# Rescheduling attention outputs, output high parts, the first token-row turn and the second SSD row factor

A Trainium2 kernel in raw Bass, reviewed for correctness before it was run.

## The reference

~~~python
import math
import jax, jax.numpy as jnp
from jax import lax
import numpy as np
D_MODEL = 1024
BATCH = 1
SEQ = 512
DEPTH = 2
DEC_BATCH = 1
DEC_SEQ = 512
PAST_LEN = 128
N_META = 16
N_MIXERS = 2
N_ATTN_LAYERS = (DEPTH + 1) // 2
N_SSD_LAYERS = DEPTH // 2
EPS = 1e-6
MLA_HEADS = 16
QK_NOPE_DIM = 64
QK_ROPE_DIM = 32
QK_HEAD_DIM = QK_NOPE_DIM + QK_ROPE_DIM
V_HEAD_DIM = 64
Q_LORA_RANK = 384
KV_LORA_RANK = 256
ROPE_BASE = 10000.0
Q_BLOCK = 128
D_INNER = 2 * D_MODEL
SSD_HEAD_DIM = 64
SSD_HEADS = D_INNER // SSD_HEAD_DIM
SSD_GROUPS = 4
HEADS_PER_GROUP = SSD_HEADS // SSD_GROUPS
D_STATE = 128
D_CONV = 5
CONV_DIM = D_INNER + 2 * SSD_GROUPS * D_STATE
CHUNK = 128
META_PAD = CHUNK - N_META
FFN_HIDDEN = -(-8 * D_MODEL // (3 * 256)) * 256
kernel_name = 'hybrid_mla_ssd_encoder'
def rmsnorm(x, w):
    xf = x.astype(jnp.float32)
    y = xf * lax.rsqrt(jnp.mean(xf * xf, axis=-1, keepdims=True) + EPS) * w.astype(jnp.float32)
    return y.astype(x.dtype)
def apply_rope(x, pos):
    x_pass, x_rot = jnp.split(x, [QK_NOPE_DIM], axis=-1)
    half = QK_ROPE_DIM // 2
    inv_freq = ROPE_BASE ** (-jnp.arange(half, dtype=jnp.float32) / half)
    ang = pos[:, None] * inv_freq[None, :]
    cos = jnp.cos(ang)[None, :, None, :]
    sin = jnp.sin(ang)[None, :, None, :]
    xr = x_rot.astype(jnp.float32)
    x1, x2 = xr[..., :half], xr[..., half:]
    rot = jnp.concatenate([x1 * cos - x2 * sin, x1 * sin + x2 * cos], axis=-1)
    return jnp.concatenate([x_pass, rot.astype(x.dtype)], axis=-1)
def block_attention(q, k, v):
    b, L, H, dq = q.shape
    nb = -(-L // Q_BLOCK)
    pad = nb * Q_BLOCK - L
    qp = jnp.pad(q, ((0, 0), (0, pad), (0, 0), (0, 0)))
    qp = jnp.moveaxis(qp.reshape(b, nb, Q_BLOCK, H, dq), 1, 0)
    scale = 1.0 / math.sqrt(QK_HEAD_DIM)
    def one_block(qb):
        s = jnp.einsum('bqhd,bkhd->bhqk', qb, k, preferred_element_type=jnp.float32) * scale
        p = jax.nn.softmax(s, axis=-1)
        return jnp.einsum('bhqk,bkhd->bqhd', p.astype(v.dtype), v)
    out = lax.map(one_block, qp)
    out = jnp.moveaxis(out, 0, 1).reshape(b, nb * Q_BLOCK, H, V_HEAD_DIM)
    return out[:, :L]
def mla_mixer(u, w_in, q_norm, kv_norm, w_q_up, w_kv_up, q_head_norm, k_head_norm, w_out):
    b, L, _ = u.shape
    c_q, c_kv, k_rope = jnp.split(u @ w_in, [Q_LORA_RANK, Q_LORA_RANK + KV_LORA_RANK], axis=-1)
    q = (rmsnorm(c_q, q_norm) @ w_q_up).reshape(b, L, MLA_HEADS, QK_HEAD_DIM)
    kv = (rmsnorm(c_kv, kv_norm) @ w_kv_up).reshape(b, L, MLA_HEADS, QK_NOPE_DIM + V_HEAD_DIM)
    k_nope, v = jnp.split(kv, [QK_NOPE_DIM], axis=-1)
    k = jnp.concatenate(
        [k_nope, jnp.broadcast_to(k_rope[:, :, None, :], (b, L, MLA_HEADS, QK_ROPE_DIM))], axis=-1)
    q = rmsnorm(q, q_head_norm)
    k = rmsnorm(k, k_head_norm)
    pos = jnp.arange(L, dtype=jnp.float32)
    q = apply_rope(q, pos)
    k = apply_rope(k, pos)
    o = block_attention(q, k, v)
    return o.reshape(b, L, MLA_HEADS * V_HEAD_DIM) @ w_out
def depthwise_conv(x, w, bias):
    y = lax.conv_general_dilated(
        x, w[:, None, :].astype(x.dtype), window_strides=(1,),
        padding=[(D_CONV // 2, D_CONV // 2)],
        dimension_numbers=('NWC', 'WIO', 'NWC'), feature_group_count=x.shape[-1])
    return y + bias.astype(x.dtype)
def ssd_chunked(X, A, B, C):
    b, T = X.shape[0], X.shape[1]
    nc = T // CHUNK
    X = X.reshape(b, nc, CHUNK, SSD_GROUPS, HEADS_PER_GROUP, SSD_HEAD_DIM)
    A = A.reshape(b, nc, CHUNK, SSD_GROUPS, HEADS_PER_GROUP)
    B = B.reshape(b, nc, CHUNK, SSD_GROUPS, D_STATE)
    C = C.reshape(b, nc, CHUNK, SSD_GROUPS, D_STATE)
    a_cs = jnp.cumsum(A, axis=2)
    seg = a_cs[:, :, :, None] - a_cs[:, :, None, :]
    mask = jnp.tril(jnp.ones((CHUNK, CHUNK), dtype=bool))[:, :, None, None]
    l_mat = jnp.exp(jnp.where(mask, seg, -jnp.inf))
    y_diag = jnp.einsum('bclgn,bcsgn,bclsgj,bcsgjp->bclgjp', C, B, l_mat, X)
    decay_states = jnp.exp(a_cs[:, :, -1:] - a_cs)
    states = jnp.einsum('bclgn,bclgj,bclgjp->bcgjpn', B, decay_states, X)
    chunk_decay = jnp.exp(a_cs[:, :, -1])
    def step(carry, inp):
        st, dc = inp
        return carry * dc[..., None, None] + st, carry
    init = jnp.zeros((b, SSD_GROUPS, HEADS_PER_GROUP, SSD_HEAD_DIM, D_STATE), jnp.float32)
    _, prev = lax.scan(step, init, (jnp.moveaxis(states, 1, 0), jnp.moveaxis(chunk_decay, 1, 0)))
    prev = jnp.moveaxis(prev, 0, 1)
    y_off = jnp.einsum('bclgn,bcgjpn,bclgj->bclgjp', C, prev, jnp.exp(a_cs))
    return (y_diag + y_off).reshape(b, T, SSD_GROUPS, HEADS_PER_GROUP, SSD_HEAD_DIM)
def ssd_mixer(u, w_in, conv_w, conv_b, dt_bias, a_log, d_skip, norm_w, w_out):
    b, L, _ = u.shape
    z, xbc, dt_raw = jnp.split(u @ w_in, [D_INNER, D_INNER + CONV_DIM], axis=-1)
    xbc = jax.nn.silu(depthwise_conv(xbc, conv_w, conv_b))
    gn = SSD_GROUPS * D_STATE
    xs, bm, cm = jnp.split(xbc.astype(jnp.float32), [D_INNER, D_INNER + gn], axis=-1)
    xs = xs.reshape(b, L, SSD_GROUPS, HEADS_PER_GROUP, SSD_HEAD_DIM)
    bm = bm.reshape(b, L, SSD_GROUPS, D_STATE)
    cm = cm.reshape(b, L, SSD_GROUPS, D_STATE)
    dt = jax.nn.softplus(dt_raw.astype(jnp.float32).reshape(b, L, 2, SSD_GROUPS, HEADS_PER_GROUP)
                         + dt_bias.astype(jnp.float32).reshape(2, SSD_GROUPS, HEADS_PER_GROUP))
    a = -jnp.exp(a_log.astype(jnp.float32)).reshape(2, SSD_GROUPS, HEADS_PER_GROUP)
    def pad_front(t):
        return jnp.pad(t, ((0, 0), (META_PAD, 0)) + ((0, 0),) * (t.ndim - 2))
    xs_p, b_p, c_p, dt_p = pad_front(xs), pad_front(bm), pad_front(cm), pad_front(dt)
    def direction(d, reverse):
        fl = (lambda t: jnp.flip(t, axis=1)) if reverse else (lambda t: t)
        dt_d = fl(dt_p[:, :, d])
        y_d = ssd_chunked(fl(xs_p) * dt_d[..., None], dt_d * a[d], fl(b_p), fl(c_p))
        return fl(y_d)
    y = direction(0, False) + direction(1, True)
    y = y[:, META_PAD:] + d_skip.astype(jnp.float32).reshape(SSD_GROUPS, HEADS_PER_GROUP)[..., None] * xs
    y = y.reshape(b, L, D_INNER) * jax.nn.silu(z.astype(jnp.float32))
    y = rmsnorm(y, norm_w).astype(u.dtype)
    return y @ w_out
def swiglu(u, w_gate, w_up, w_down):
    return (jax.nn.silu(u @ w_gate) * (u @ w_up)) @ w_down
def encode(x, meta_tokens, mix_norm, ffn_norm, attn_p, ssd_p, ffn_p, final_norm):
    b = x.shape[0]
    meta = jnp.broadcast_to(meta_tokens.astype(x.dtype)[None], (b, N_META, D_MODEL))
    h = jnp.concatenate([meta, x], axis=1)
    ia, ib = 0, 0
    for layer in range(DEPTH):
        u = rmsnorm(h, mix_norm[layer])
        if layer % N_MIXERS == 0:
            h = h + mla_mixer(u, *[p[ia] for p in attn_p])
            ia += 1
        else:
            h = h + ssd_mixer(u, *[p[ib] for p in ssd_p])
            ib += 1
        u = rmsnorm(h, ffn_norm[layer])
        h = h + swiglu(u, *[p[layer] for p in ffn_p])
    h = rmsnorm(h, final_norm)
    return h[:, N_META:]
def setup_inputs(seed: int = 0) -> dict:
    key = jax.random.key(seed)
    ks = iter(jax.random.split(key, 40))
    def nrm(shape, scale):
        return jax.random.normal(next(ks), shape, jnp.float32) * scale
    def gain(shape):
        return 1.0 + nrm(shape, 0.02)
    out_scale = (2.0 * DEPTH) ** -0.5
    na, ns = N_ATTN_LAYERS, N_SSD_LAYERS
    dt0 = jnp.exp(jax.random.uniform(next(ks), (ns, 2, SSD_HEADS), jnp.float32,
                                     math.log(1e-3), math.log(1e-1)))
    dt_bias = dt0 + jnp.log(-jnp.expm1(-dt0))
    a_log = jnp.log(jax.random.uniform(next(ks), (ns, 2, SSD_HEADS), jnp.float32, 1.0, 16.0))
    return {
        'x_prompt': nrm((BATCH, SEQ, D_MODEL), 1.0),
        'x_sample': nrm((DEC_BATCH, DEC_SEQ, D_MODEL), 1.0),
        'meta_tokens': nrm((N_META, D_MODEL), 1.0),
        'mix_norm': gain((DEPTH, D_MODEL)),
        'ffn_norm': gain((DEPTH, D_MODEL)),
        'mla_w_in': nrm((na, D_MODEL, Q_LORA_RANK + KV_LORA_RANK + QK_ROPE_DIM), D_MODEL ** -0.5),
        'mla_q_norm': gain((na, Q_LORA_RANK)),
        'mla_kv_norm': gain((na, KV_LORA_RANK)),
        'mla_w_q_up': nrm((na, Q_LORA_RANK, MLA_HEADS * QK_HEAD_DIM), Q_LORA_RANK ** -0.5),
        'mla_w_kv_up': nrm((na, KV_LORA_RANK, MLA_HEADS * (QK_NOPE_DIM + V_HEAD_DIM)), KV_LORA_RANK ** -0.5),
        'mla_q_head_norm': gain((na, QK_HEAD_DIM)),
        'mla_k_head_norm': gain((na, QK_HEAD_DIM)),
        'mla_w_out': nrm((na, MLA_HEADS * V_HEAD_DIM, D_MODEL), (MLA_HEADS * V_HEAD_DIM) ** -0.5 * out_scale),
        'ssd_w_in': nrm((ns, D_MODEL, 2 * D_INNER + 2 * SSD_GROUPS * D_STATE + 2 * SSD_HEADS), D_MODEL ** -0.5),
        'ssd_conv_w': nrm((ns, D_CONV, CONV_DIM), D_CONV ** -0.5),
        'ssd_conv_b': nrm((ns, CONV_DIM), 0.01),
        'ssd_dt_bias': dt_bias,
        'ssd_a_log': a_log,
        'ssd_d': gain((ns, SSD_HEADS)),
        'ssd_norm': gain((ns, D_INNER)),
        'ssd_w_out': nrm((ns, D_INNER, D_MODEL), D_INNER ** -0.5 * out_scale),
        'ffn_w_gate': nrm((DEPTH, D_MODEL, FFN_HIDDEN), D_MODEL ** -0.5),
        'ffn_w_up': nrm((DEPTH, D_MODEL, FFN_HIDDEN), D_MODEL ** -0.5),
        'ffn_w_down': nrm((DEPTH, FFN_HIDDEN, D_MODEL), FFN_HIDDEN ** -0.5 * out_scale),
        'final_norm': gain((D_MODEL,)),
    }
def reference(x_prompt, x_sample, meta_tokens, mix_norm, ffn_norm,
              mla_w_in, mla_q_norm, mla_kv_norm, mla_w_q_up, mla_w_kv_up,
              mla_q_head_norm, mla_k_head_norm, mla_w_out,
              ssd_w_in, ssd_conv_w, ssd_conv_b, ssd_dt_bias, ssd_a_log, ssd_d, ssd_norm, ssd_w_out,
              ffn_w_gate, ffn_w_up, ffn_w_down, final_norm):
    attn_p = (mla_w_in, mla_q_norm, mla_kv_norm, mla_w_q_up, mla_w_kv_up,
              mla_q_head_norm, mla_k_head_norm, mla_w_out)
    ssd_p = (ssd_w_in, ssd_conv_w, ssd_conv_b, ssd_dt_bias, ssd_a_log, ssd_d, ssd_norm, ssd_w_out)
    ffn_p = (ffn_w_gate, ffn_w_up, ffn_w_down)
    y_prompt = encode(x_prompt, meta_tokens, mix_norm, ffn_norm, attn_p, ssd_p, ffn_p, final_norm)
    y_sample = encode(x_sample, meta_tokens, mix_norm, ffn_norm, attn_p, ssd_p, ffn_p, final_norm)
    return (y_prompt, y_sample)
_drawn_inputs = setup_inputs
def setup_inputs(seed=0):
    import zlib
    import numpy as np
    out = dict(_drawn_inputs(seed))
    spreads = {}
    factors = {'mix_norm': 4.183,
     'ffn_norm': 4.657,
     'mla_q_norm': 8.0,
     'mla_kv_norm': 8.0,
     'mla_q_head_norm': 8.0,
     'mla_k_head_norm': 8.0,
     'ssd_conv_b': 49.212,
     'ssd_d': 64.0,
     'ssd_norm': 44.849,
     'final_norm': 8.132}
    for name, (base, spread) in spreads.items():
        noise = np.random.default_rng([zlib.crc32(name.encode()), seed]).standard_normal(out[name].shape)
        drawn = base * np.exp(spread * noise) if base else spread * noise
        out[name] = __import__('jax').numpy.asarray(drawn.astype(out[name].dtype))
    for name, factor in factors.items():
        out[name] = (out[name] * factor).astype(out[name].dtype)
    return out
~~~

## The kernel before

This version passed the check below.

Parts that the change does not touch are left out, as marked.

~~~python
import math
from contextlib import ExitStack, contextmanager
import numpy as np
import concourse.bass as bass
from concourse import mybir
F32 = mybir.dt.float32
F32R = mybir.dt.float32r
I32 = mybir.dt.int32
ALU = mybir.AluOpType
ACT = mybir.ActivationFunctionType
AX_X = mybir.AxisListType.X
AX_XY = mybir.AxisListType.XY
P = 128
D_MODEL = 1024
N_META = 16
SEQ = 512
NSEQ = 2
L = N_META + SEQ
T = NSEQ * L
CH = 88
NC = T // CH
CS = L // CH
NB = 3
NT = T // NB
CB = NC // NB
KD = D_MODEL // P
EPS = 1e-6
HEADS, NOPE, ROPE, VD = 16, 64, 32, 64
QK = NOPE + ROPE
PAIRS = HEADS // 2
Q_RANK, KV_RANK = 384, 256
KQ, KKV = Q_RANK // P, KV_RANK // P
D_INNER, GROUPS, D_STATE, D_CONV, SHEADS, SP_ = 2048, 4, 128, 5, 32, 64
CONV_TILES = (D_INNER + 2 * GROUPS * D_STATE) // P
Z_TILES = D_INNER // P
TILES_PER_GROUP = Z_TILES // GROUPS
HPG = SHEADS // GROUPS
FFN = 2816
F_TILES = FFN // P
F_STEP = 2
F_STEPS = F_TILES // F_STEP
BLK = 8
CK = 128
CPS = SEQ // CK
WIN = NSEQ * CPS
WINS = WIN + NSEQ
HALF = 4
GC = HPG * SP_
SCAN = GROUPS * WIN
JOBS = 7
FIRST_STATES = (0, 2, 1, 4, 3, 6, 5)
READS = 7
YSLOTS = 5
HBACK = 4
SUMS_TO_FFN1 = 6
Z_UNITS_FREE = 37
TAIL_ON_POOL = (43, 32)
HIGHS_TO_OUT = KD + KQ + KKV
POOL_OUT = 5
HIGH_OUTS = ((14, 4), (14, 5), (14, 6), (14, 9), (15, 0), (15, 4), (15, 9))
ROWS_TO_FFN1 = 6
WHI_TO_FFN1 = 36
DVE_TILES = 4
VECTOR_FIRST = 3
VECTOR_OUTS = ((0, 0), (1, 0), (2, 0), (0, 1), (1, 1), (2, 1), (3, 0), (3, 1), (4, 1), (5, 1), (6, 1), (7, 1))
SP_OUTS = ((0, 0), (1, 0), (2, 0), (0, 1), (1, 1), (2, 1), (3, 1), (5, 1), (7, 1))
ACT_OUTS = ((3, 0), (4, 0), (4, 1), (5, 0), (6, 0), (6, 1), (7, 0))
FACTOR_BANKS = (2, 5)
SOON = 4
TURN_BANKS = (4, 6, 7, 4)
LAST_TURN_BANKS = (0, 1, 3, 4)
CW = 106
KB = 5
KW = NSEQ * KB
QHALF = L // 2
PER_HEAD = NSEQ * KB
A_SCORE, A_TURN, A_OUT, A_PREP, A_STAT = 0, 2, 4, 5, 7
TURN_FIRST = 3
Q_FIRST = 5
CHAIN_V, CHAIN_A = 128, 160
RING = 4
FLT_MAX = 3.4028234663852886e38
V_PARTS = tuple((w, w + 2) for w in range(0, KW, 2))
HG_LOADS = 8
ZORDER = (5, 6, 7, 0, 1, 2, 3, 4)
U_MLA_IN = KQ + KKV + 1
U_PAIR = 2
U_OUT = KD
U_FFN = F_TILES * 3
U_DT = 1
U_SSD_IN = CONV_TILES + Z_TILES
U_SSD_OUT = Z_TILES * KD // BLK
# ... lines 93 to 99 left out
UNITS = U0_FFN1 + U_FFN
# ... lines 101 to 104 left out
V_Z = U0_SSD_IN + CONV_TILES
V_OUT = V_Z + Z_TILES
V_FFN1 = V_OUT + GROUPS * NSEQ * KD // 2
KH = KD // 2
PRODUCT_PAIRS = 2 * (F_STEPS - 1)
SLOTS = 5
PLAIN = 2 * F_STEP
LAST_PAIR = PRODUCT_PAIRS - 1
# ... lines 113 to 122 left out
QUADRANT = {2: 0, 7: 3, 4: 2, 3: 1}
ENDS = {q: k for k, q in QUADRANT.items()}
TAPPED = {1: 0, 6: 1, 7: 3}
TAKEN = {0: 1, 3: 2, 2: 3, 1: 4}
UP_TAKEN = {0: 1, 3: 2, 1: 3, 2: 4}
LAST_UP_TAKEN = {0: 1, 3: 2, 2: 3, 1: 4}
PRODUCTS = 7 * PRODUCT_PAIRS
DOWN_ORDER = (1, 5, 6, 3, 7, 2, 4)
DOWN_GROUPS = (F_STEPS - 1) // 2
DOWN_PAIRS = 2 * DOWN_GROUPS
OPERANDS = len(DOWN_ORDER)
FACTOR_TIMES = 2 * OPERANDS
OPERAND_SLOTS = (3, 6, 8, 10, 12, 14, 16)
DOWN_PRODUCTS = PRODUCTS + OPERANDS * DOWN_PAIRS
HALVES = ((1, 0), (5, 0), (1, 1), (3, 0), (6, 0), (5, 1), (6, 1), (3, 1), (7, 0), (2, 0), (7, 1), (2, 1), (4, 0), (4, 1))
FIRST_HALVES = [k for k, x in HALVES if x == 0]
UNTIL = {(6, 0): (1, 0), (6, 1): (1, 1), (7, 0): (6, 0), (7, 1): (6, 1), (4, 0): (7, 0), (4, 1): (7, 1),
         (3, 0): (5, 0), (5, 1): (3, 0), (3, 1): (5, 1), (2, 0): (3, 1), (2, 1): (2, 0)}
UNTIL_LAST = {(1, 0): (4, 0), (1, 1): (4, 1), (5, 0): (2, 1)}
ADDED_TO = {1: (0, 0), 5: (1, 1), 6: (0, 1), 3: (0, 1), 7: (1, 1), 2: (0, 0), 4: (1, 0)}
WHOLE_LOWS, POOL_LOWS = (0, 1), (3, 2)
LATE_LOWS = {4: 3, 5: 5, 6: 7}
SECOND_AFTER, FIRST_AFTER, THIRD_AFTER, FOURTH_AFTER = 1, 2, 10, 11
WEIGHTS_HIGH = 10
PLAIN_LOWS = (10, 12)
# ... lines 148 to 195 left out
COLS = {}
_n = 0
for _name, _w in (("mix0", KD), ("ffn0", KD), ("mix1", KD), ("ffn1", KD), ("final", KD),
                  ("q_norm", KQ), ("kv_norm", KKV), ("q_head", 2), ("k_nope", 1), ("k_rope", 1),
                  ("conv", CONV_TILES * (D_CONV + 1)), ("skip", Z_TILES), ("ssd_norm", Z_TILES)):
    COLS[_name] = _n
    _n += _w
NCOLS = _n
C_IDENT, C_PAIR, C_UPPER, C_LOWER, C_ONES, C_STRICT_LOWER, C_STRICT_UPPER, C_MASK = (P * k for k in range(8))
M_QE, M_QO, M_KE, M_KO, M_ROPE = range(5)
NCONST = C_MASK + 5
K_R1, K_R1SQ, K_A, K_B, K_A2, K_B2, K_RR, K_V, K_TMP, K_QS, K_KF, K_BV, K_RB = 0, 1, 2, 3, 4, 5, 6, 7, 9, 11, 13, 15, 16
INPUTS = ("x", "w", "cols", "rows", "const", "trig")
# ... lines 209 to 273 left out
PREP, STATS = prep_orders()
# ... lines 275 to 281 left out
HALF_ORDER = ((0, 0), (0, 1), (1, 0), (1, 1))
def makes_keys(j):
    return j % 2 == 0 and j + 2 < HEADS
def half_turns(x):
    return (4, 7 if makes_keys(x) else 6, 9, 11)
def half_at_turn(t, late=0):
    t -= late
    for x in (t // PER_HEAD - 1, t // PER_HEAD):
# ... lines 290 to 305 left out
def encoder(nc, tensors):
    base = ExitStack()
    def sem(name):
        return base.enter_context(nc.semaphore(name))
    def sb(name, shape, dt=F32, stack=None):
        return (stack or base).enter_context(nc.sbuf_tensor(name, shape, dt))
    x_d, w_d, cols_d, rows_d, const_d, trig_d, out_d = (tensors[n] for n in INPUTS + ("out",))
    saved_d = nc.dram_tensor("saved", (KD, P, T), F32, kind="Internal").ap()
    bc_d = nc.dram_tensor("bc", (2 * GROUPS, P, T), F32, kind="Internal").ap()
    xt_d = nc.dram_tensor("xt", (P, WINS, (Z_TILES + GROUPS) * P), F32, kind="Internal").ap()
    z_d = nc.dram_tensor("zt", (GROUPS, WIN, P, GC), F32, kind="Internal").ap()
    hid_d = nc.dram_tensor("hid", (F_STEP, P, T), F32, kind="Internal").ap()
    opd_d = [nc.dram_tensor(f"opd{k}", (OPERANDS, DOWN_GROUPS, P, F_STEP * w), F32, kind="Internal").ap()
             for k, w in enumerate((L, SEQ))]
    keys_d = nc.dram_tensor("keyf", (PAIRS, 2 * KW, CW), F32, kind="Internal").ap()
    sums_d = nc.dram_tensor("sumf", (PAIRS, 2 * KW, CW), F32, kind="Internal").ap()
    rows2_d = nc.dram_tensor("expo", (2, P, WIN * CK), F32, kind="Internal").ap()
# ... lines 323 to 325 left out
    H = sb("H", [P, KD, T])
    cols = sb("cols", [P, NCOLS])
    const = sb("const", [P, NCONST])
    TOK = sb("TOK", [CW, 17, KW])
    SQ = sb("SQ", [P, T])
    with ExitStack() as s:
        OPS = sb("OPS", [P, 2, SEQ], F32R, s)
    SS = sb("SS", [P, T])
    RMS = sb("RMS", [P, T])
    RT = sb("RT", [P, 3, WINS])
    KS = sb("KS", [CW, 2, KW])
    MX = sb("MX", [CW, RING])
    SINV = RT[0:CW, 0:2, :]
# ... lines 339 to 354 left out
    with ExitStack() as s:
        UF = [sb(f"UF{k}", [P, KD, T], F32, s) for k in range(2)]
    Uhi, Ulo = sb("Uhi", [P, KD, T], F32R, low), sb("Ulo", [P, KD, T], F32R, low)
    with ExitStack() as s:
        Chi, Clo = sb("Chi", [P, KQ + KKV, T], F32R, s), sb("Clo", [P, KQ + KKV, T], F32R, s)
        KR = [sb(f"KR{h}", [P, T], F32, s) for h in range(2)]
        with ExitStack() as s2:
            SSQ = [sb(f"SSQ{k}", [P, T], F32, s2) for k in range(2)]
            CF = [sb(f"CF{k}", [P, T], F32, s2) for k in range(2)]
        with ExitStack() as s2:
            KFB = sb("KFB", [P, NSEQ, KB * CW], F32, s2)
            VH = [sb("VH0", [CW, KW, P], F32R, s2)]
            PR = [sb(f"PR{k}", [CW, L], F32, s2) for k in range(2)]
            PTL = [sb("PTLb", [CW, KB - TURN_FIRST, L], F32R, s2)]
# ... lines 369 to 372 left out
    with ExitStack() as s:
        GATE, SILU, HID = (sb(n, [P, T], F32, s) for n in ("GATE", "SILU", "HID"))
        with ExitStack() as s2:
            TS = [[sb(f"T{k}", [P, 2, KH, L], F32R, s2) for k in range(1, 4)]]
        with ExitStack() as s2:
            TFS = [[sb(f"TF{k}", [P, 2, KH, L], F32, s2) for k in range(1, 4)]]
        with ExitStack() as s2:
            TS.append([sb(f"T{k}r", [P, 2, KH, SEQ], F32R, s2) for k in range(1, 4)])
        with ExitStack() as s2:
            TFS.append([sb(f"TF{k}r", [P, 2, KH, SEQ], F32, s2) for k in range(1, 4)])
            SUMS = [[sb(n, [P, KH * P], F32, s2) for n in ("S1r", "S4r", "O6")]]
# ... lines 384 to 386 left out
    with ExitStack() as s:
        DT, EXPC, WST = (sb(n, [P, 2, WINS, SHEADS], F32, s) for n in ("DT", "EXPC", "WST"))
        DECAY = sb("DECAY", [P, 2, WIN, SHEADS], F32, s)
        ROWS = sb("ROWS", [P, 2, 2, SHEADS], F32, s)
        SKIPR, SSY, DIAG = sb("SKIPR", [P, SHEADS], F32, s), sb("SSY", [P, WIN, GROUPS], F32, s), sb("DIAG", [P, CPS], F32, s)
        KAP = [sb(f"KAP{k}", [P, CPS, HPG], F32, s) for k in range(2)]
        with ExitStack() as s2:
# ... lines 394 to 397 left out
            with ExitStack() as s3:
                XWF = [sb(f"XWF{k}", [P, GC], F32, s3)[:] for k in range(CPS)]
            YTlo = sb("YTlo", [P, CPS, SEQ], F32R, s2)
            LHS = [sb(f"LHS{k}", [P, 2, SEQ], F32R, s2) for k in range(2)]
            RH = [sb(f"RH{k}", [P, 2, HPG, CK], F32R, s2) for k in range(2)]
        with ExitStack() as s2:
            XTT = [sb(f"XTT{k}", [P, WINS, P], F32, s2) for k in range(2)]
            ZB = [sb(f"ZB{k}", [P, GC], F32, s2) for k in range(4)]
            sb("PADX", [P, 512], F32, s2)
            with ExitStack() as s3:
                XC = sb("XC", [P, T], F32, s3)
                YC = [sb(f"YC{k}", [P, T], F32, s3) for k in range(2)]
                YS = [sb(f"YS{k}", [P, T], F32, s3) for k in range(2)]
            with ExitStack() as s3:
                XB, E1, E2, E3, LND, A, CS_ = (sb(n, [P, 2, WINS, SHEADS], F32, s3)
                                               for n in ("XB", "E1", "E2", "E3", "LND", "A", "CSUM"))
                TOT, TOTM = sb("TOT", [P, 2, WIN, SHEADS], F32, s3), sb("TOTM", [P, NSEQ, SHEADS], F32, s3)
                KT = sb("KT", [P, WIN, P], F32, s3)
                RWhi, RWlo = (sb(n, [P, WIN * CK], F32R, s3) for n in ("RWhi", "RWlo"))
        with ExitStack() as s2:
            HB = [sb(f"HB{k}", [P, SEQ], F32, s2) for k in range(HBACK)]
    low.close()
    with ExitStack() as s:
        STF, STB = sb("STF", [P, CPS, GC], F32, s), sb("STB", [P, CPS - 1, GC], F32, s)
        Z = [sb(f"Z{k}", [P, GC], F32, s) for k in range(2)]
        M = [sb(f"M{k}", [P, HPG, CK], F32, s) for k in range(2)]
        XW = [sb(f"XW{k}", [P, GC], F32, s) for k in range(2)]
        Y = [sb(f"Y{k}", [P, GC], F32, s) for k in range(YSLOTS)]
        X1 = sb("X1", [P, CPS + 1, GC], F32, s)
        BCH1, CCH1 = (sb(n, [P, SEQ], F32, s) for n in ("BCH1", "CCH1"))
        GD = sb("GD", [P, CPS, CK], F32, s)
        BTOK1 = sb("BTOK1", [P, CPS + 1, P], F32, s)
        JUNK = sb("JUNK", [P, GC], F32, s)
        G = [sb(f"G{k}", [P, CPS, CK], F32, s) for k in range(2)]
    X, BTOK, BCH, CCH = [X0, X1], [BTOK0, BTOK1], [BCH0, BCH1], [CCH0, CCH1]
# ... lines 433 to 506 left out
    SQRING, FIRST_RING = (SS, SQ, GATE, SILU), (SS, SQ, KR[0], SSQ[1])
    TA, TB = ([t[:, k * GC:(k + 1) * GC] for k in range(2)] for t in (SQ, SS))
    KX = RMS[:, 0:GC]
    XWF += [RMS[:, GC:2 * GC], TA[1], TB[1]]
    with ExitStack() as s:
        sb("HIGHQ", [P, 2, T], F32, s)
        QS = [sb(f"QS{h}", [P, T], F32, s)[:] for h in range(2)]
        sb("HIGHK", [P, 2, T], F32, s)
        KSC = [sb(f"KSC{h}", [P, T], F32, s)[:] for h in range(2)]
    with ExitStack() as s:
        QHI, QLO, KHI, KLO = ([sb(f"{n}{h}", [P, T], F32R, s) for h in range(2)] for n in ("QHI", "QLO", "KHI", "KLO"))
        PTH = sb("PTH", [CW, KB, L], F32R, s)
        PTL.insert(0, sb("PTLa", [CW, TURN_FIRST, L], F32R, s))
        V = sb("V", [CW, KW, 2, P], F32, s)
        VH.append(sb("VH1", [CW, KW, P], F32R, s))
        OB = sb("OB", [P, QHALF], F32, s)
        KFT = sb("KFT", [2 * KW, CW], F32, s)
    SINVB, SUMT = SS, H[0:2 * KW, PAIRS - 1, T - CW:T]
    PS = base.enter_context(nc.psum_tensor("PS", [P, 8, 512], F32))
    STAT_BANK = 6
# ... lines 527 to 544 left out
    def turn_bank(r, j):
        return (LAST_TURN_BANKS if r == GROUPS * NSEQ - 1 else TURN_BANKS)[j]
    def win(i, k):
        return i % NSEQ * CPS + k
# ... lines 549 to 616 left out
    def _(sp):
# ... lines 618 to 738 left out
        def save_plain(f, k):
            sp.wait_ge(f.plain_hid.sem, f.plain_hid.at(k + 1))
            sp.dma_start(f.tile(hid_d[k]), f.tile(HID)).then_inc(f.plain_out.sem, 16)
# ... lines 742 to 772 left out
        def load_last_group(f):
            for k in range(F_STEP):
                sp.wait_ge(f.prod_done.sem, f.prod_done.at(
                    f.at[PRODUCT_PAIRS + DOWN_PAIRS - (1 if f.first else 3), DOWN_ORDER[k]] + 1))
                sp.dma_start(f.plain_hidden[k][1].bitcast(F32), f.tile(hid_d[k])).then_inc(f.hid_in[k][0].sem, 16)
# ... lines 778 to 843 left out
        for k in range(2):
            sp.wait_ge(xt_out[k], 16 * (Z_TILES + GROUPS) // 2)
            sp.wait_ge(bc_out[k], 16 * GROUPS)
        sp.wait_ge(rows_out, 16 * 2)
# ... lines 848 to 882 left out
    def _(pool):
# ... lines 884 to 1119 left out
        pool.wait_ge(sum_ready, SUMS_TO_FFN1)
        pool.wait_ge(row_ready, ROWS_TO_FFN1)
        s = (V_FFN1 + 3) % 2
        c.want(raw_full[s], 16)
# ... lines 1124 to 1137 left out
    def _(pe):
# ... lines 1139 to 1178 left out
        def spread_half(s, bank):
            for k in range(CPS):
                ins = mm(PS[:, bank, k * CK:(k + 1) * CK],
                         RT[:, 0, s * CPS + k:s * CPS + k + 1].broadcast_to([P, P]), ident)
            return ins
        def spread_meta(bank):
            for s in range(NSEQ):
                ins = mm(PS[:, bank, s * N_META:(s + 1) * N_META],
                         RT[:, 0, WIN + s:WIN + s + 1].broadcast_to([P, P]), ident[:, 0:N_META])
            return ins
        def sums_inside():
            pe.wait_ge(sum_ready, c.want(sum_ready))
            sums_by_window(STAT_BANK, WINS, SS).then_inc(stat_full, c.adds(stat_full))
        def factors_inside():
            pe.wait_ge(row_ready, c.want(row_ready))
            for s in range(NSEQ):
                ins = spread_half(s, 6 + s)
# ... lines 1196 to 1340 left out
        def turn_probs(t):
            pe.wait_ge(p_full, t + 1)
            for b in range(KB):
# ... lines 1344 to 1347 left out
                if b in (TURN_FIRST - 1, KB - 1):
                    ins.then_inc(pt_full, 1)
        def outputs(x, s, h):
            pe.wait_ge(pt_high, 2 * last_block(x, s, h) + 2)
            pe.wait_ge(pt_low, 2 * last_block(x, s, h) + 2)
# ... lines 1353 to 1372 left out
        ins.then_inc(pair_full, 1)
        pe.wait_ge(row_ready, c.want(row_ready))
        key_norms(0, 0)
        key_norms(0, 1)
# ... lines 1377 to 1394 left out
        project_v(0, 2, 2)
        pe.wait_ge(prep_taken, PREP["ks", 0, 0] + 1)
        project_v(0, 3)
        pe.wait_ge(prep_taken, PREP["v", 0, 0] + 1)
        project_v(0, 4, 6)
        for j in range(HEADS):
            nxt = j + 1
            for n in range(PER_HEAD):
                t = j * PER_HEAD + n
                scores(t)
                if t >= 1:
                    turn_probs(t - 1)
                if nxt < HEADS:
                    if nxt % 2 == 0 and n == 2:
                        turn_factors(nxt // 2)
                    if nxt % 2 and j and n == 2:
                        turn_sums(j // 2 - 1)
                    if n == 0 and nxt % 2 == 0:
                        key_norms(nxt // 2, 1)
                    if n < 4:
                        project_q(nxt, n // 2, n % 2)
                    elif n < 6:
                        query_norms(nxt, n - 4)
                    if nxt % 4 == 0 and n >= 5:
                        project_v(nxt // 4, n - 5, A_PREP + (n - 5) % 2)
                    if makes_keys(j):
                        if n in (6, 8):
                            project_k((nxt + 1) // 2, n // 2 - 3)
                        if n == 9:
                            key_norms((nxt + 1) // 2, 0)
                if half_at_turn(t):
                    outputs(*half_at_turn(t))
        t = HEADS * PER_HEAD
        turn_probs(t - 1)
        pe.wait_ge(stats_taken, len(STATS))
        pe.wait_ge(p_full, t)
        spread_sums(0)
        outputs(HEADS - 1, 1, 1)
        spread_sums(1)
        now["slot"] = None
        for m in range(U_OUT):
            enter_unit(U0_OUT + m)
            pe.wait_ge(grp_free[m % 2], c.want(grp_free[m % 2]))
            if m == 1:
# ... lines 1439 to 1441 left out
        def feed_forward(f, b0):
# ... lines 1443 to 1594 left out
            def after_real_tile(kt):
# ... lines 1596 to 1598 left out
                if kt == 5:
                    pe.wait_ge(row_ready, c.want(row_ready))
                    for s in range(NSEQ):
                        ins = spread_half(s, (2, 5)[s])
# ... lines 1603 to 1686 left out
        for t in range(CONV_TILES):
# ... lines 1688 to 1690 left out
            for kt in range(KD):
                for p, (W, Xs) in enumerate(((Whi, Uhi), (Whi, Ulo), (Wlo, Uhi))):
                    for n in range(NB):
                        ins = mm(group(g)[:, n, :], W[now["slot"]][:, kt, :], Xs[:, kt, n * NT:(n + 1) * NT],
                                 start=(kt == 0 and p == 0), stop=(kt == KD - 1 and p == 2))
                if t == 1 and kt == 0:
                    turn_dt()
                    sums_inside()
                if t == 1 and kt == 4:
                    factors_inside()
                if t == 1 and kt == 6:
                    meta_inside()
                if kt == 2 and 0 <= t - 3 < Z_TILES + GROUPS:
                    to_meta_rows(t - 3)
                if kt == 6 and 0 <= t - 2 < Z_TILES + GROUPS:
                    to_token_rows(t - 2)
            ins.then_inc(to_vector[g], c.adds(to_vector[g]))
        for g in range(2):
            pe.wait_ge(grp_free[g], c.ahead(grp_free[g]))
        pe.wait_ge(xt_taken, 2 * (Z_TILES + GROUPS))
        def cumulative_sums():
            pe.wait_ge(a_ready, 1)
            mm(PS[:, 5, 0:WINS * SHEADS], upper, A[:, 0].rearrange("p w h -> p (w h)"))
            mm(PS[:, 5, WINS * SHEADS:WINS * SHEADS + NSEQ * SHEADS], is_meta.broadcast_to([P, P]),
               A[:, 0, WIN:, :].rearrange("p w h -> p (w h)"))
            at = (WINS + NSEQ) * SHEADS
            for e in range(2):
                ins = mm(PS[:, 5, at + e * Z_TILES:at + (e + 1) * Z_TILES],
                         ident[:, e * SP_:e * SP_ + 1].broadcast_to([P, P]), col("skip", 0, Z_TILES))
            ins.then_inc(tab_full, 1)
            mm(PS[:, 6, 0:WINS * SHEADS], lower, A[:, 1].rearrange("p w h -> p (w h)")).then_inc(tab_full, 1)
# ... lines 1722 to 1844 left out
        for n in range(SCAN):
# ... lines 1846 to 1851 left out
            else:
                pe.wait_ge(row_ready, c.want(row_ready))
                pe.wait_ge(m_ready, 2 * SCAN)
                spread_half(0, FACTOR_BANKS[0]).then_inc(ssd_rms, 1)
# ... lines 1856 to 1921 left out
        for m in range(KD):
            out_projection(last, m)
            if m == 1:
                pe.wait_ge(row_ready, c.want(row_ready))
                pe.wait_ge(o_taken, READS * (last + 1))
                spread_half(1, FACTOR_BANKS[1]).then_inc(ssd_rms, 1)
# ... lines 1928 to 1938 left out
        last_sums(1).then_inc(stat_full, c.adds(stat_full))
        pe.wait_ge(row_ready, c.want(row_ready))
        for s in range(NSEQ):
            spread_half(s, (2, 5)[s]).then_inc(spread_full, c.adds(spread_full))
        spread_half(0, 6).then_inc(tail_factors.sem, 1)
    @block.scalar
    def _(act):
# ... lines 1946 to 1968 left out
        for s in (*w_free, *grp_free):
            act.sem_inc(s, 1)
        act.wait_ge(const_in, c.want(const_in, 16 * 2))
        for k in range(KD):
# ... lines 1973 to 1981 left out
        for m in range(KQ + KKV):
# ... lines 1983 to 1987 left out
            act.wait_ge(act_steps, c.given(act_steps))
            act.sem_inc(grp_free[b], 1)
            gain = col("q_norm", m) if m < KQ else col("kv_norm", m - KQ)
            act.activation(Chi[:, m, :], CF[b][:], ACT.Copy, scale=gain).then_inc(hi_ready, c.adds(hi_ready))
# ... lines 1992 to 1995 left out
        act.wait_ge(rope_raw, 1)
        act.sem_inc(grp_free[1], 1)
        act.wait_ge(sum_ready, c.want(sum_ready))
        act.wait_ge(stat_full, c.want(stat_full, 3))
# ... lines 2000 to 2091 left out
        for j in range(HEADS):
            nxt = j + 1
            for n in range(PER_HEAD):
                t = j * PER_HEAD + n
                more_k = makes_keys(j)
                if half_at_turn(t, 1):
                    other_half(*half_at_turn(t, 1))
                if nxt < HEADS and n in (2, 4):
                    take_q(nxt, n // 2 - 1)
# ... lines 2101 to 2109 left out
                if nxt < HEADS:
# ... lines 2111 to 2116 left out
                    if more_k and n == 9:
                        copy_k((nxt + 1) // 2, 1)
                if (j, n) in HIGH_OUTS:
                    high_out(HIGH_OUTS.index((j, n)))
                if split_unit(j) is not None and n == (4, 0, 5)[j % 4]:
                    high_weights(j)
# ... lines 2123 to 2132 left out
        def take_factors():
# ... lines 2134 to 2139 left out
            act.wait_ge(spread_taken, c.given(spread_taken))
            act.sem_inc(rms_ready, 1)
        def last_squares():
            for k in range(4, KD):
# ... lines 2144 to 2147 left out
        def plain_silu(f):
            act.wait_ge(gate_ready, c.want(gate_ready))
            act.activation(f.tile(SILU), f.tile(GATE), ACT.Silu).then_inc(silu_ready, c.adds(silu_ready))
# ... lines 2151 to 2280 left out
        def silu_rows(t):
            act.wait_ge(yc_ready, t + 1)
            if t - 2 >= Z_TILES:
                act.wait_ge(bc_out[t % 2], 16 * ((t - 2 - Z_TILES) // 2 + 1))
            act.activation(YS[t % 2][:], YC[t % 2][:], ACT.Silu).then_inc(ys_ready, 1)
            if t >= Z_TILES:
                act.wait_ge(ys_ready, t + 1)
                act.dma_start(bc_d[t - Z_TILES], YS[t % 2][:]).then_inc(bc_out[t % 2], 16)
        for t in range(CONV_TILES + 1):
            if 0 <= t - 3 < Z_TILES + GROUPS:
# ... lines 2291 to 2297 left out
        def take_gates(group_):
            for i, w in enumerate(ZORDER):
                n = group_ * WIN + i
                act.wait_ge(z_full, n + 1)
                if n >= 4:
                    act.wait_ge(z_out[n % 4], 16 * (n // 4))
                act.activation(ZB[n % 4][:], PS[:, w, :], ACT.Silu, scale=RT[:, 0, w:w + 1]).then_inc(z_taken, 1)
                act.wait_ge(z_taken, n + 1)
                act.dma_start(z_d[group_, w], ZB[n % 4][:]).then_inc(z_out[n % 4], 16)
# ... lines 2307 to 2335 left out
        def high_part(n):
# ... lines 2337 to 2340 left out
            elif n == SCAN + 3:
                act.wait_ge(row_ready, ROWS_TO_FFN1)
            elif n >= 2:
                act.wait_ge(proj_full, 2 * (n - 1))
# ... lines 2345 to 2361 left out
        def output_squares(n):
# ... lines 2363 to 2366 left out
            act.activation(JUNK[:], Y[n % YSLOTS][:], ACT.Square,
                           accum_out=SSY[:, win(i, k), i // NSEQ:i // NSEQ + 1]).then_inc(ysq_done, 1)
        take_bc(0)
        exponentials(0)
# ... lines 2371 to 2456 left out
    def _(vec):
# ... lines 2458 to 2572 left out
        def chain(at, n):
            ap = PS[0:CW, A_STAT, at:at + n * KW]
            return ap if n == 1 else ap.rearrange("p (k w) -> p k w", w=KW)
        def chain_seed(y, v, a, sign):
            step(vec.tensor_scalar(a.bitcast(I32), v.bitcast(I32), 1, None, ALU.logical_shift_right))
            step(vec.tensor_scalar(y.bitcast(I32), a.bitcast(I32), -1.0, float(0x5F3759DF - (sign < 0) * 2**31), ALU.mult, ALU.add))
        def chain_product(y, v, a):
            step(vec.tensor_tensor(a, v, y, ALU.mult))
            step(vec.scalar_tensor_tensor(a, a, -0.5, y, ALU.mult, ALU.mult))
        def chain_round(y, v, a):
            chain_product(y, v, a)
            step(vec.scalar_tensor_tensor(y, a, 1.5, y, ALU.add, ALU.mult))
# ... lines 2585 to 2697 left out
        for j in range(HEADS):
            nxt = j + 1
            for n in range(PER_HEAD):
# ... lines 2701 to 2712 left out
                if half_at_turn(t, 1):
                    add_outputs(*half_at_turn(t, 1))
                if makes_keys(j) and n in (7, 9):
                    take_k((nxt + 1) // 2, n // 2 - 3)
# ... lines 2717 to 2734 left out
        for k in range(POOL_OUT, KD):
            low_out(k)
        def window_factor(sums, width, w0=0):
            r, v, tmp = (RT[:, k, w0:w0 + sums.shape[1]] for k in range(3))
            step(vec.tensor_scalar(v, sums, 1.0 / width, EPS, ALU.mult, ALU.add))
            rsqrt(r, v, tmp)
        def add_to_h(m, b, final):
            vec.wait_ge(to_vector[b], c.want(to_vector[b]))
            ins = vec.tensor_tensor(banks(H[:, m, :]), banks(H[:, m, :]), group(b), ALU.add)
            if final:
                ins.then_inc(vec_steps, c.adds(vec_steps))
                vec.wait_ge(vec_steps, c.given(vec_steps))
                vec.sem_inc(grp_free[b], 1)
                vec.sem_inc(h_ready, 1)
            else:
                ins.then_inc(grp_free[b], c.adds(grp_free[b]))
# ... lines 2751 to 2774 left out
        def plain_gate(f, g):
            vec.wait_ge(to_vector[g], c.want(to_vector[g]))
            step(vec.tensor_tensor(f.rows(GATE[:]), f.group(g), f.rows(RMS[:]), ALU.mult)
                 if f.first else
                 vec.tensor_tensor(seqs(f.tile(GATE)), f.group(g), f.rows(RMS[:]), ALU.mult))
            vec.sem_inc(grp_free[g], 1)
            vec.sem_inc(gate_ready, 1)
        def plain_up(f, g):
            vec.wait_ge(to_vector[g], c.want(to_vector[g]))
            step(vec.tensor_tensor(f.group(g), f.group(g), f.rows(RMS[:]), ALU.mult))
        def plain_product(f, g, k):
# ... lines 2786 to 2788 left out
            x, y = (banks(t[:]) if f.first else seqs(f.tile(t)) for t in (HID, SILU))
            step(vec.tensor_tensor(x, f.group(g), y, ALU.mult))
            vec.sem_inc(grp_free[g], 1)
            vec.sem_inc(f.plain_hid.sem, 1)
        def take_quadrant(f, p, q):
            k = ENDS[q]
# ... lines 2795 to 2818 left out
        def add_down(f, m, g, final):
# ... lines 2820 to 2822 left out
            if final:
                step(ins)
                vec.sem_inc(grp_free[g], 1)
                vec.sem_inc(h_ready, 1)
            else:
                ins.then_inc(grp_free[g], c.adds(grp_free[g]))
# ... lines 2829 to 3014 left out
        def row_factor(f):
            vec.wait_ge(stat_full, c.want(stat_full))
            window_factor(f.sums, D_MODEL)
            vec.sem_inc(row_ready, 1)
        f = feeds[0]
        row_factor(f)
# ... lines 3021 to 3040 left out
        vec.wait_ge(stat_full, c.want(stat_full))
        window_factor(PS[:, STAT_BANK, 0:WINS], D_MODEL)
        vec.wait_ge(dt_turned, 1)
        for at, n, bank, x in ((0, WIN, 7, 0), (WIN, NSEQ, 6, 2 * SHEADS)):
            step(vec.tensor_tensor(DT[:, :, at:at + n, :].rearrange("p d w h -> p w d h"),
                                   PS[:, bank, x:x + n * 2 * SHEADS].rearrange("p (w d h) -> p w d h", w=n, d=2),
                                   RT[:, 0, at:at + n].unsqueeze(2).unsqueeze(3).broadcast_to([P, n, 2, SHEADS]),
                                   ALU.mult))
        vec.sem_inc(row_ready, 1)
        vec.wait_ge(rms_ready, c.want(rms_ready))
        def conv(t, g):
# ... lines 3052 to 3056 left out
            step(vec.tensor_tensor(banks(XC[:]), group(g), banks(RMS[:]), ALU.mult))
            vec.sem_inc(grp_free[g], 1)
            x = seqs(XC[:])
            if t >= 2:
# ... lines 3061 to 3072 left out
        for t in range(CONV_TILES):
            conv(t, (b ^ 1, b)[t % 2])
        vec.wait_ge(xt_full, 2 * (Z_TILES + GROUPS))
        for k in range(2):
            vec.wait_ge(bc_out[k], 16 * GROUPS)
# ... lines 3078 to 3091 left out
        for d in range(2):
            step(vec.scalar_tensor_tensor(A[:, d], DT[:, d], -1.0,
                                          ROWS[:, 1, d].unsqueeze(1).broadcast_to([P, WINS, SHEADS]),
                                          ALU.mult, ALU.mult))
        vec.sem_inc(a_ready, 1)
        vec.tensor_scalar(E2[:], DT[:], float(2.0 ** -63), None, ALU.max).then_inc(exp_in, 1)
        vec.wait_ge(exp_out, 4)
# ... lines 3099 to 3106 left out
        step(vec.tensor_copy(SKIPR[:].rearrange("p (j e) -> p e j", e=2),
                             PS[:, 5, at:at + SHEADS].rearrange("p (e j) -> p e j", e=2)))
        vec.sem_inc(tab_taken, 1)
        vec.wait_ge(tab_full, 2)
        step(vec.tensor_copy(CS_[:, 1].rearrange("p w h -> p (w h)"), PS[:, 6, 0:WINS * SHEADS]))
        vec.sem_inc(tab_taken, 1)
        vec.sem_inc(exp_in, 1)
        vec.wait_ge(tab_full, 3)
        step(vec.tensor_copy(TOT[:].rearrange("p d w h -> p (d w h)"), PS[:, 7, :]))
        vec.sem_inc(tab_taken, 1)
        for d in range(2):
            step(vec.tensor_tensor(KT[:, :, d * SHEADS:(d + 1) * SHEADS], LND[:, d, 0:WIN, :], CS_[:, d, 0:WIN, :],
                                   ALU.subtract))
            step(vec.tensor_copy(KT[:, :, (2 + d) * SHEADS:(3 + d) * SHEADS], CS_[:, d, 0:WIN, :]))
        vec.sem_inc(kt_ready, 1)
        for d in range(2):
            step(vec.tensor_tensor(WST[:, d, 0:WIN], TOT[:, d], CS_[:, d, 0:WIN], ALU.subtract))
        step(vec.tensor_tensor(WST[:, 0, WIN:], TOTM[:], CS_[:, 0, WIN:], ALU.subtract))
        step(vec.scalar_tensor_tensor(WST[:, 0], WST[:, 0], 0.0, LND[:, 0], ALU.min, ALU.add))
        step(vec.scalar_tensor_tensor(WST[:, 1, 0:WIN], WST[:, 1, 0:WIN], 0.0, LND[:, 1, 0:WIN], ALU.min, ALU.add))
        vec.sem_inc(exp_in, 1)
        vec.wait_ge(exp_out, 8)
        step(vec.tensor_scalar(WST[:, 0, WIN:], WST[:, 0, WIN:], is_meta, None, ALU.mult))
# ... lines 3130 to 3134 left out
        for k in range(2):
# ... lines 3136 to 3138 left out
            step(vec.tensor_tensor(LHS[k][:].rearrange("p d t -> p (d t)"), two[:, 0:1].broadcast_to([P, 2 * SEQ]),
                                   two[:, 1:2].broadcast_to([P, 2 * SEQ]), ALU.add))
        vec.sem_inc(cleared, 1)
        last = GROUPS * NSEQ - 1
        def weigh(i, q):
            J = JOBS * i + q
# ... lines 3145 to 3178 left out
        def diagonal(i):
            vec.wait_ge(g_ready, i + 1)
            step(vec.tensor_tensor(GD[:], G[i % 2][:], ident.unsqueeze(1).broadcast_to([P, CPS, CK]), ALU.mult))
            step(vec.tensor_reduce(DIAG[:], GD[:], AX_X, ALU.add))
            if i >= 2:
                vec.wait_ge(kx_done, CPS * (i - 1))
# ... lines 3185 to 3211 left out
                                     YThi[:, j, :].bitcast(F32), ALU.mult, ALU.subtract).then_inc(t_taken, 1)
        def add_output(r, m):
            vec.wait_ge(proj_full, KD * r + m + 1)
            h = seqs(H[:, m, :])[:, r % NSEQ, N_META:]
            if r < NSEQ:
                if r == 0 and m == 0:
                    vec.wait_ge(h_saved, 16 * KD)
                vec.tensor_copy(h, PS[:, 6 + m % 2, :]).then_inc(proj_taken, 1)
            else:
                vec.tensor_tensor(h, h, PS[:, 6 + m % 2, :], ALU.add).then_inc(proj_taken, 1)
        def half_factor(s):
            ws = slice(s * CPS, (s + 1) * CPS)
            step(vec.tensor_reduce(RT[:, 2, ws], SSY[:, ws, :], AX_X, ALU.add))
            window_factor(RT[:, 2, ws], D_INNER, s * CPS)
            vec.sem_inc(row_ready, 1)
        def mix(s, k):
            j = s * KD + k
            h = real_half(H[:, k, :], s)
            vec.wait_ge(ssd_rms, s + 1)
            vec.wait_ge(proj_taken, KD * (last - 1 + s) + k + 1)
            vec.wait_ge(h_back[j % HBACK], given_back[j % HBACK] + 16 * (j // HBACK + 1))
            step(vec.tensor_tensor(h, h, PS[:, FACTOR_BANKS[s], :], ALU.mult))
            vec.tensor_tensor(h, h, HB[j % HBACK][:], ALU.add).then_inc(h_ready, c.adds(h_ready))
        for q in range(JOBS):
            weigh(0, q)
        vec.wait_ge(z_full, GROUPS * WIN)
        take_state(0, 0)
# ... lines 3239 to 3260 left out
        for n in range(SCAN + 1):
# ... lines 3262 to 3267 left out
            if n == SCAN:
                mix(0, 1)
                add_output(last - 1, KD - 2)
                mix(0, 2)
                add_output(last - 1, KD - 1)
            if k and i < last:
# ... lines 3274 to 3279 left out
                diagonal(i + 1)
            if k == 0 and i:
                for j in range(CPS - 1):
                    low_rows(r, j)
            if k and i and n < SCAN - 1:
                add_output(r, 2 * k)
            if n == SCAN - 1:
                mix(0, 0)
            if 0 < n < SCAN and k < CPS - 1:
                read(n, 1)
            if k == 0 and i:
                low_rows(r, CPS - 1)
            if n == SCAN:
                mix(0, 3)
            if k and i < last:
                if i:
                    weigh(i + 1, 2 * k)
                take_state(i + 1, 2 * k - 1)
            if n == 0:
                weigh(1, 0)
            if n + 1 < SCAN:
                weigh_bc(n + 1)
            if n == SCAN - CPS + 1:
                vec.wait_ge(ysq_done, SCAN - CPS)
                half_factor(0)
            if n == SCAN:
                vec.wait_ge(ysq_done, SCAN)
                half_factor(1)
                continue
            if k == 0 and i:
                add_output(r, 0)
            if k == 0 and i < last:
                if i:
                    weigh(i + 1, 0)
                take_state(i + 1, 0)
            if i and n < SCAN - 1:
                add_output(r, 2 * k + 1)
            if k and i < last:
                take_state(i + 1, 2 * k)
            if n == 2:
                diagonal(1)
        for m in range(KD):
# ... lines 3322 to 3324 left out
            if m + SOON < KD:
                mix(0, m + SOON)
            elif m % 2:
                mix(1, (m - SOON) // 2)
            low_half(0, m)
        low_weights_out(SCAN + 1)
        for k in range(KD):
            if k >= SOON // 2:
                mix(1, k)
            if k:
                low_half(1, k - 1)
# ... lines 3336 to 3368 left out
        step(vec.tensor_tensor(seqs(f.tile(GATE)), PS[:, 6:8, :], real(RMS[:]), ALU.mult))
        vec.sem_inc(f.third_taken.sem, 1)
        vec.sem_inc(gate_ready, 1)
        third_difference(f)
        fourth_difference(f)
# ... lines 3374 to 3379 left out
        vec.wait_ge(stat_full, c.want(stat_full))
        step(vec.tensor_reduce(RT[:, 2, 0:WIN], PS[:, 2, 0:2 * WIN].rearrange("p (a w) -> p w a", a=2), AX_X, ALU.add))
        window_factor(RT[:, 2, 0:WIN], D_MODEL)
        vec.sem_inc(row_ready, 1)
        spreads = {VECTOR_OUTS[0]: 6, VECTOR_OUTS[VECTOR_FIRST]: 1}
        for k, s in VECTOR_OUTS:
# ... lines 3386 to 3420 left out
def weight_stream(a):
# ... lines 3422 to 3435 left out
    if U_DT:
        s_in = a["ssd_w_in"][0]
        z, xbc, dt = np.split(s_in, [D_INNER, D_INNER + CONV_TILES * P], 1)
        parts.append(blocks(pad_to(dt, P)).reshape(-1, P, P))
        parts.append(blocks(xbc).reshape(-1, P, P))
        parts.append(blocks(z).reshape(-1, P, P))
        o = blocks(a["ssd_w_out"][0])
        for j in range(0, Z_TILES, 2):
            parts.append(o[:, j:j + 2].reshape(-1, P, P))
    parts.append(ffn_units(a["ffn_w_gate"][1], a["ffn_w_up"][1], a["ffn_w_down"][1]))
# ... lines 3446 to 3487 left out
def kernel(**inputs):
# ... lines 3489 to 3502 left out
    tensors = {n: nc.dram_tensor("in_" + n, v.shape, mybir.dt.from_np(v.dtype), kind="ExternalInput").ap()
               for n, v in arrays.items()}
    tensors["out"] = nc.dram_tensor("out", (KD, P, T), F32, kind="ExternalOutput").ap()
# ... lines 3506 to 3510 left out
~~~

## The change

The change shortens stalls at four places in the encoder. The tensor engine issues each half of an attention output right after turning the previous probabilities, and the scalar engine's high-part copies of the outputs are spaced to match. In the SSD input projection, the first token-row turn waits until its unit's last k-tile. At the end of the scan, the second half's row factor is computed with a Newton chain whose scratch lies in a free PSUM bank, and one residual mix moves behind it so that the factor is released sooner.

~~~diff
--- before.py
+++ after.py
@@ -56,9 +56,9 @@
 Z_UNITS_FREE = 37
 TAIL_ON_POOL = (43, 32)
 HIGHS_TO_OUT = KD + KQ + KKV
 POOL_OUT = 5
-HIGH_OUTS = ((14, 4), (14, 5), (14, 6), (14, 9), (15, 0), (15, 4), (15, 9))
+HIGH_OUTS = ((14, 4), (14, 5), (14, 8), (15, 0), (15, 3), (15, 5), (15, 8))
 ROWS_TO_FFN1 = 6
 WHI_TO_FFN1 = 36
 DVE_TILES = 4
 VECTOR_FIRST = 3
@@ -1403,8 +1403,10 @@
                 t = j * PER_HEAD + n
                 scores(t)
                 if t >= 1:
                     turn_probs(t - 1)
+                if half_at_turn(t):
+                    outputs(*half_at_turn(t))
                 if nxt < HEADS:
                     if nxt % 2 == 0 and n == 2:
                         turn_factors(nxt // 2)
                     if nxt % 2 and j and n == 2:
@@ -1421,10 +1423,8 @@
                         if n in (6, 8):
                             project_k((nxt + 1) // 2, n // 2 - 3)
                         if n == 9:
                             key_norms((nxt + 1) // 2, 0)
-                if half_at_turn(t):
-                    outputs(*half_at_turn(t))
         t = HEADS * PER_HEAD
         turn_probs(t - 1)
         pe.wait_ge(stats_taken, len(STATS))
         pe.wait_ge(p_full, t)
@@ -1701,9 +1701,9 @@
                 if t == 1 and kt == 6:
                     meta_inside()
                 if kt == 2 and 0 <= t - 3 < Z_TILES + GROUPS:
                     to_meta_rows(t - 3)
-                if kt == 6 and 0 <= t - 2 < Z_TILES + GROUPS:
+                if kt == (KD - 1 if t == 2 else 6) and 0 <= t - 2 < Z_TILES + GROUPS:
                     to_token_rows(t - 2)
             ins.then_inc(to_vector[g], c.adds(to_vector[g]))
         for g in range(2):
             pe.wait_ge(grp_free[g], c.ahead(grp_free[g]))
@@ -3220,11 +3220,22 @@
             else:
                 vec.tensor_tensor(h, h, PS[:, 6 + m % 2, :], ALU.add).then_inc(proj_taken, 1)
         def half_factor(s):
             ws = slice(s * CPS, (s + 1) * CPS)
-            step(vec.tensor_reduce(RT[:, 2, ws], SSY[:, ws, :], AX_X, ALU.add))
-            window_factor(RT[:, 2, ws], D_INNER, s * CPS)
-            vec.sem_inc(row_ready, 1)
+            if s == 0:
+                step(vec.tensor_reduce(RT[:, 2, ws], SSY[:, ws, :], AX_X, ALU.add))
+                window_factor(RT[:, 2, ws], D_INNER, 0)
+                vec.sem_inc(row_ready, 1)
+                return
+            y = RT[:, 0, ws]
+            v, a = (PS[:, LAST_TURN_BANKS[0], k * CPS:(k + 1) * CPS] for k in range(2))
+            step(vec.tensor_reduce(a, SSY[:, ws, :], AX_X, ALU.add))
+            step(vec.tensor_scalar(v, a, 1.0 / D_INNER, EPS, ALU.mult, ALU.add))
+            chain_seed(y, v, a, 1)
+            chain_round(y, v, a)
+            chain_round(y, v, a)
+            chain_product(y, v, a)
+            vec.scalar_tensor_tensor(y, a, 1.5, y, ALU.add, ALU.mult).then_inc(row_ready, 1)
         def mix(s, k):
             j = s * KD + k
             h = real_half(H[:, k, :], s)
             vec.wait_ge(ssd_rms, s + 1)
@@ -3288,10 +3299,8 @@
             if 0 < n < SCAN and k < CPS - 1:
                 read(n, 1)
             if k == 0 and i:
                 low_rows(r, CPS - 1)
-            if n == SCAN:
-                mix(0, 3)
             if k and i < last:
                 if i:
                     weigh(i + 1, 2 * k)
                 take_state(i + 1, 2 * k - 1)
@@ -3304,8 +3313,9 @@
                 half_factor(0)
             if n == SCAN:
                 vec.wait_ge(ysq_done, SCAN)
                 half_factor(1)
+                mix(0, 3)
                 continue
             if k == 0 and i:
                 add_output(r, 0)
             if k == 0 and i < last:
~~~

## The check

The check is the build for the chip, then a run in the instruction-level simulator with its race detector on. The run must end, and the outputs must be finite and agree with the reference within bounds. The ways it can end:

A. it passes
B. a data race: two accesses to the same memory (SBUF, PSUM or DRAM) that nothing orders, a PSUM bank conflict among them
C. a semaphore race: a wait that different increments can meet, or an increment or clear that is not ordered with a wait and can change what the wait sees
D. deadlock or hang: instructions wait on each other for ever, whether the build finds the cycle, the simulator stops, or the run times out
E. NaN or inf turns up in an output or on the way
F. wrong values: finite, but they differ from the reference by more than the check allows
G. a read of memory that was never written or still holds another tile's data, or an access out of bounds
H. the build refuses the kernel: no space, an operand or instruction that the hardware rules do not allow, or a check of the builder such as low-precision accumulation
I. the chip stops the program with an error

## The review, before the run

**PSUM scratch in `half_factor(1)`.** This deserves the least trust. `v` and `a` are columns 0:4 and 4:8 of bank `LAST_TURN_BANKS[0]` = 0.
- The bank's last filler is the turn of round `last` = 7, j = 0. Its readers are the scalar engine, which makes `YThi`, and `low_rows(7, 0)` on the vector engine.
- `low_rows` consumes `YThi[:, j, :]`, so the scalar read must already be ordered before it.
- At `n == SCAN`, `low_rows(7, 0..3)` all precede `half_factor(1)` in the vector queue.
- With `mix(0, 3)` moved behind, no vector-step wait is visible between the read in `low_rows(7, 0)` and the `tensor_reduce` write. That is a write-after-read on one in-order engine with three more `low_rows` between, not a read-after-write. It is safe on a FIFO engine; a detector that demanded a semaphore here would be the main route to B.
- The tensor engine meanwhile writes banks 6 and 7 (`out_projection`), 2 (`spread_half(0, ...)`), and 1, 3, 4 (the other turns). It waits on `row_ready` after m == 1, before bank 5 and long before FFN1 can reach bank 0. The last chain instruction carries that increment and is also the last reader of `a`.

**Operand rules.** The skill page "PSUM — Partial Sum Buffer" allows one PSUM tensor input per vector instruction and 4-byte writes.
- `a = v*y`, `a = (a*-0.5)*y` and `y = (a+1.5)*y` each take one PSUM operand, because `y` is `RT[:, 0, ws]` in SBUF.
- All dtypes are F32 or I32. The attention chain on `A_STAT` is built the same way.

**Numerics.** With sign 1 the seed constant is 0x5F3759DF. Two `chain_round` calls plus the final product and update make three Newton steps: about 3e-2, 2e-3, 5e-6, then fp32 level. Mean and EPS are applied as in `window_factor`. The result lands in `RT[:, 0, 4:8]`, where `spread_half(1)` reads it.

**`row_ready` count.** There is still one increment per half. It is now attached to the instruction that writes `y`, which is a real completion signal. Each intermediate dependency goes through `step`.

**`mix(0, 3)` moved.** The order of mixes stays 0, 1, 2, 3, 4, so the `h_ready` and `HB[j % 4]` counts are unchanged. It still waits for `ssd_rms` ≥ 1, its own `proj_taken` and `h_back`. The `ysq_done` ≥ 32 wait ahead of it depends on `Y` squares, not on this mix. Bank 2 is still read by `mix(0, 4..7)` afterwards, so nothing could have relied on its earlier release.

**Attention outputs earlier.** Halves fall at turns 4, 6 or 7, 9 and 11.
- The calls they now pass are `project_q` (n = 1), `query_norms` (n = 4), `project_v` (n = 6 and 9, odd heads) and `key_norms` (n = 9, even heads).
- `project_k` runs at n = 6 and 8. Key-making heads have outputs at 4, 7, 9 and 1, so their relative order does not change.
- - `outputs` at turn t needs no block later than t−2, which was turned in the tensor engine's turn t−1.
- Visible consumers lag by a turn: `half_at_turn(t, 1)`, `take_q` at 2 and 4, `take_k` at 7 and 9. They therefore do not need work now placed behind `outputs`. A hidden statistics consumer standing ahead of a low part would be a cycle; nothing visible suggests one.
- The `pt_high` and `pt_low` thresholds are absolute, so moving the call cannot weaken them.

**`HIGH_OUTS`.** There are still seven distinct (j, n) pairs in ascending order, so indices 0..6 are each emitted once. Only index 6 moves earlier, from (15,9) to (15,8). Pair 6's sums are turned at (14,2), long before. Later highs only delay the low parts; the vector engine's run after its loop.

**`to_token_rows(0)` at kt 7.** It is still emitted once, before `to_meta_rows(0)` at t = 3. It has its own instructions, so the outer `ins` remains the last conv matmul and `to_vector[g]` is attached to the right one. It waits on tile 0's silu, not on tile 2.

**Uninitialised reads and space.** Both scratch slices are written before they are read. No allocation changes.

Chances: A 0.79, B 0.07, C 0.02, D 0.06, E 0.01, F 0.02, G 0.01, H 0.02, I 0.00.

Forecast: A

## The result

The version failed with a data race.

~~~text
RaceCondition: Single-core race (core 0)
WRITE(PS) without proper synchronization with prior op READ(PS) which is DVE instruction #2211, but this WRITE is only synchronized with DVE instructions through #2208.
Prior Instruction I-35550 : DVE TensorScalarPtr wait:S[t_hi]>=29 out=[dt.float32r@YTlo_set:[[2048, 128], [1, 512]]] in=[dt.float32@PS_set:[[4096, 128], [1, 512]], dt.float32@cols_set+221:[[225, 128], [1, 1]], dt.float32@YThi_set:[[2048, 128], [1, 512]]] op0=AluOpType.mult reverse0=False op1=AluOpType.subtract reverse1=False apply_transpose=False is_tensor_scalar_addr=False is_scalar_tensor_tensor=True is_tensor_tensor_scan=False negate_second_output=False  update:S[t_taken]++1
Current Instruction I-35558 : DVE TensorReduce wait:S[ysq_done]>=32 out=[dt.float32@PS_set+4:[[4096, 128], [1, 4]]] in=[dt.float32@SSY_set+16:[[32, 128], [4, 4], [1, 4]]] op=AluOpType.add axis=AxisListType.X  update:S[vec_steps]++1
~~~

## The repair

A later version passed the same check. Against the failing version:

~~~diff
--- before.py
+++ after.py
@@ -3222,18 +3222,19 @@
         def half_factor(s):
             ws = slice(s * CPS, (s + 1) * CPS)
             if s == 0:
                 step(vec.tensor_reduce(RT[:, 2, ws], SSY[:, ws, :], AX_X, ALU.add))
                 window_factor(RT[:, 2, ws], D_INNER, 0)
                 vec.sem_inc(row_ready, 1)
                 return
             y = RT[:, 0, ws]
             v, a = (PS[:, LAST_TURN_BANKS[0], k * CPS:(k + 1) * CPS] for k in range(2))
+            vec.wait_ge(t_taken, CPS * (last + 1))
             step(vec.tensor_reduce(a, SSY[:, ws, :], AX_X, ALU.add))
             step(vec.tensor_scalar(v, a, 1.0 / D_INNER, EPS, ALU.mult, ALU.add))
             chain_seed(y, v, a, 1)
             chain_round(y, v, a)
             chain_round(y, v, a)
             chain_product(y, v, a)
             vec.scalar_tensor_tensor(y, a, 1.5, y, ALU.add, ALU.mult).then_inc(row_ready, 1)
         def mix(s, k):
             j = s * KD + k
~~~

## Why

**The fault.** The second call of `half_factor` overwrites PSUM columns that an earlier vector instruction has read, and no wait covers that read's completion.

With `LAST_TURN_BANKS = (0, 1, 3, 4)`, the scratch `a` is `PS[:, 0, 4:8]`. This is the tool's write `PS_set+4:[[4096, 128], [1, 4]]`. The instruction is `step(vec.tensor_reduce(a, SSY[:, ws, :], AX_X, ALU.add))`, and its `SSY_set+16` is the slice for s = 1: window 4 times 4 groups.

The prior read covers 512 columns of `PS_set` at offset 0, so bank 0. It writes the first 512 columns of `YTlo`, waits for `t_hi` >= 29 and increments `t_taken`. 29 is 4 * 7 + 1, which fits `low_rows(7, 0)`, the first low part of the last round. Its last printed line is `YThi[:, j, :].bitcast(F32), ALU.mult, ALU.subtract).then_inc(t_taken, 1)`: it signals, but the vector queue does not wait for it.

**The order at `n == SCAN`.** From `mix(0, 1)` on, the vector queue runs:
- `mix(0, 1)`, then `add_output(last - 1, KD - 2)`;
- `mix(0, 2)`, a `step` multiply and a bare add;
- `add_output(last - 1, KD - 1)`, one bare add;
- `low_rows` 0, 1, 2 and 3;
- `vec.wait_ge(ysq_done, SCAN)` and `half_factor(1)`.

If #2211 is `low_rows(7, 0)`, counting back one instruction per line gives #2210 for the `add_output`, #2209 for the bare add of `mix(0, 2)`, and #2208 for its `step` multiply. "Synchronized through #2208" then means that this `step` is the last self-wait before the new write. `ysq_done` counts the scalar engine's squares and orders nothing after #2208 here. The bodies of `step` and most of `low_rows` are not printed, so the count is an inference, though it matches exactly.

**Two edits meet.** The old code wrote the reduction to `RT[:, 2, ws]` in SBUF, so bank 0 was not touched. It also had `mix(0, 3)` between `low_rows(r, CPS - 1)` and `half_factor(1)`. That mix contains a `step`, whose wait would have followed the four low parts. The change moved the scratch into bank 0 and took that wait away in the same place.

Only the first write is exposed. Every later chain write follows the `step` of the reduction, which comes after #2211.

**The repair.** One line does it: `vec.wait_ge(t_taken, CPS * (last + 1))`. `last` is `GROUPS * NSEQ - 1` = 7, so the threshold is 4 * 8 = 32. That equals four `low_rows` in each of eight rounds, with one increment each. At 32, all low parts have completed, and with them the last vector read of bank 0. The increment rides on the reading instruction itself, so this is a real completion order and cures the race rather than hiding it.

The scalar engine's read for `YThi` was already ordered, because `low_rows` waits for `t_hi`. The repair leaves the attention outputs, `HIGH_OUTS`, the token-row turn, the Newton chain and the place of `mix(0, 3)` as they were, and the later version passed. None of them needed changing.

**Not settled.** Putting `mix(0, 3)` back ahead of `half_factor(1)` might also satisfy the detector; not run. No failing values were shown, since the run stopped at the race.

## On a chip

Harm on a chip is unlikely, and nothing shown proves it either way. The read comes four instructions before the write in the vector engine's queue, which the Trainium skill's PSUM page calls strict FIFO, and its VectorE page reports that one intervening instruction already removed the stale reads it measured. Those measurements are of reads after writes, though, and no page measures a PSUM write after a read on one engine.

## The review in hindsight

The review found the exact place and the cause, then chose another letter. It named bank 0, `low_rows(7, 0)`, the `tensor_reduce` and the missing step, and wrote: "It is safe on a FIFO engine; a detector that demanded a semaphore here would be the main route to B." It gave B only 0.07.

What was assumed without checking is that queue order counts as order for the race detector when the hazard is a write after a read. The check runs the detector, not the chip, and the kernel's printed code shows how it orders the vector engine against itself. `mix` waits for `proj_taken`, which the vector engine's own `add_output` increments. `add_to_h`, in its `final` branch, waits for `vec_steps` after its own add, and dependent instructions go through `step`. The low parts end in a bare `.then_inc(t_taken, 1)`, and no printed line between them and the new write waits for it or for a later vector increment. Listing the last self-wait before the `tensor_reduce`, the `step` in `mix(0, 2)`, shows the read of bank 0 lying after it.

The rest held: the operand rules, the `row_ready` count, the attention reorder and the moved token-row turn all survive unchanged in the version that passed.

## What to carry to other kernels

When scratch moves into a reused buffer, find the last reader of those bytes on every engine, the writing engine included, and name the wait that covers its completion. Here the race detector did not accept the vector engine's program order as order, even for a write after a read several instructions earlier. When an instruction is moved away, check whether a self-wait went with it that later accesses now need. On the vector engine, a suspicion closed only with "the queue is in order" is not closed.
